# A change to a kernel

A Trainium2 kernel in Tile. Each change is traced through the code before it is run; then its result is given, and at the end why.

## The inputs

From the reference program:

~~~python
D_MODEL = 2048
BATCH = 1
SEQ = 256
DEPTH = 1
CHUNK = 64
Q_BLOCK = 128
RET_HEADS = D_MODEL // 256
RET_DK = 128
RET_DV = 128
RET_QK = RET_HEADS * RET_DK
RET_WIDTH = RET_HEADS * RET_DV
MLA_HEADS = D_MODEL // 256
MLA_NOPE = 128
MLA_ROPE = 64
MLA_DV = 128
MLA_Q_RANK = 768
MLA_KV_RANK = 512
MLA_WIDTH = MLA_HEADS * MLA_DV
MIX_WIDTH = RET_WIDTH + MLA_WIDTH
IN_SIZES = (RET_QK, RET_QK, RET_WIDTH, RET_WIDTH, MLA_Q_RANK, MLA_KV_RANK, MLA_ROPE)
IN_WIDTH = RET_QK * 2 + RET_WIDTH * 2 + MLA_Q_RANK + MLA_KV_RANK + MLA_ROPE
D_FF = 4 * D_MODEL
ROPE_BASE = 10000.0
EPS = 1e-5
DEEPNORM_ALPHA = (2.0 * DEPTH) ** 0.25
DEEPNORM_BETA = (8.0 * DEPTH) ** -0.25
kernel_name = 'hymba_retention_mla_deepnorm_block'
_drawn_inputs = setup_inputs
def setup_inputs(seed: int = 0) -> dict:
    key = jax.random.key(seed)
    ks = jax.random.split(key, 16)
    f32 = jnp.float32
    x = jax.random.normal(ks[0], (BATCH, SEQ, D_MODEL), f32)
    offset = jax.random.randint(ks[1], (BATCH, 1), 0, 1024, dtype=jnp.int32)
    positions = offset + jnp.arange(SEQ, dtype=jnp.int32)[None, :]
    col_scale = jnp.concatenate([
        jnp.ones((2 * RET_QK,), f32),
        jnp.full((RET_WIDTH,), DEEPNORM_BETA, f32),
        jnp.ones((IN_WIDTH - 2 * RET_QK - RET_WIDTH,), f32)])
    w_in = jax.random.normal(ks[2], (DEPTH, D_MODEL, IN_WIDTH), f32) * (D_MODEL ** -0.5) * col_scale
    q_norm_g = 1.0 + 0.02 * jax.random.normal(ks[3], (DEPTH, MLA_Q_RANK), f32)
    w_uq = jax.random.normal(ks[4], (DEPTH, MLA_Q_RANK, MLA_HEADS * (MLA_NOPE + MLA_ROPE)), f32) * (MLA_Q_RANK ** -0.5)
    kv_norm_g = 1.0 + 0.02 * jax.random.normal(ks[5], (DEPTH, MLA_KV_RANK), f32)
    w_uk = jax.random.normal(ks[6], (DEPTH, MLA_KV_RANK, MLA_HEADS * MLA_NOPE), f32) * (MLA_KV_RANK ** -0.5)
    w_uv = jax.random.normal(ks[7], (DEPTH, MLA_KV_RANK, MLA_HEADS * MLA_DV), f32) * (MLA_KV_RANK ** -0.5) * DEEPNORM_BETA
    ret_gn_g = 1.0 + 0.02 * jax.random.normal(ks[8], (DEPTH, RET_WIDTH), f32)
    w_out = jax.random.normal(ks[9], (DEPTH, MIX_WIDTH, D_MODEL), f32) * (MIX_WIDTH ** -0.5) * DEEPNORM_BETA
    ln1_g = 1.0 + 0.02 * jax.random.normal(ks[10], (DEPTH, D_MODEL), f32)
    ln1_b = 0.02 * jax.random.normal(ks[11], (DEPTH, D_MODEL), f32)
    w_up = jax.random.normal(ks[12], (DEPTH, D_MODEL, D_FF), f32) * (D_MODEL ** -0.5) * DEEPNORM_BETA
    w_down = jax.random.normal(ks[13], (DEPTH, D_FF, D_MODEL), f32) * (D_FF ** -0.5) * DEEPNORM_BETA
    ln2_g = 1.0 + 0.02 * jax.random.normal(ks[14], (DEPTH, D_MODEL), f32)
    ln2_b = 0.02 * jax.random.normal(ks[15], (DEPTH, D_MODEL), f32)
    return {'x': x, 'positions': positions, 'w_in': w_in, 'q_norm_g': q_norm_g, 'w_uq': w_uq,
            'kv_norm_g': kv_norm_g, 'w_uk': w_uk, 'w_uv': w_uv, 'ret_gn_g': ret_gn_g,
            'w_out': w_out, 'ln1_g': ln1_g, 'ln1_b': ln1_b, 'w_up': w_up, 'w_down': w_down,
            'ln2_g': ln2_g, 'ln2_b': ln2_b}
def setup_inputs(seed=0):
    import zlib
    import numpy as np
    out = dict(_drawn_inputs(seed))
    spreads = {}
    factors = {'q_norm_g': 8.0,
     'kv_norm_g': 8.0,
     'ret_gn_g': 34.695,
     'ln1_g': 7.81,
     'ln1_b': 7.878,
     'ln2_g': 7.739,
     'ln2_b': 7.648}
    for name, (base, spread) in spreads.items():
        noise = np.random.default_rng([zlib.crc32(name.encode()), seed]).standard_normal(out[name].shape)
        drawn = base * np.exp(spread * noise) if base else spread * noise
        out[name] = __import__('jax').numpy.asarray(drawn.astype(out[name].dtype))
    for name, factor in factors.items():
        out[name] = (out[name] * factor).astype(out[name].dtype)
    return out
~~~

## The kernel

This version passes the check below. Parts that the changes do not touch are left out, as marked.

~~~python
from contextlib import ExitStack
import numpy as np
import concourse.bass as bass
import concourse.tile as tile
from concourse import mybir
from concourse._compat import with_exitstack
F32 = mybir.dt.float32
F32R = mybir.dt.float32r
I32 = mybir.dt.int32
AF = mybir.ActivationFunctionType
ALU = mybir.AluOpType
P = 128
D = 2048
S = 256
KT = D // P
CHUNK = 64
H = 8
# ... lines 18 to 21 left out
NMLA = 1344
MAGIC = 12582912.0
TWO_PI = 6.283185307179586
C1 = 6.28125
C2 = float(np.float32(round((TWO_PI - C1) * 2 ** 17) / 2 ** 17))
C3 = float(np.float32(round((TWO_PI - C1 - C2) * 2 ** 26) / 2 ** 26))
C4 = float(np.float32(TWO_PI - C1 - C2 - C3))
HALF_PI = 1.5707963267948966
PI_LO = 3.1415925
NRAW = 3
ORDER = (tuple(range(16)), (14, 15, 11, 12, 13) + tuple(range(11)))
# ... lines 33 to 39 stand in the diff
LATE_AT = 5
# ... lines 41 to 46 stand in the diff
STAGE_AT = 24
NSLOT = 5
X_AFTER = {0: (1, 1), 1: (2, 2), 3: (4, 4), 6: (8, 4), 10: (12, 4)}
class Cols:
    def __init__(self, pieces, width):
        self.pieces = pieces
        self.width = width
    def __getitem__(self, key):
        i, a = divmod(key[1].start, self.width)
        return self.pieces[i][:, a:a + key[1].stop - key[1].start]
class Job:
    def __init__(self, load, pieces, slotted):
        self.load = load
        self.pieces = pieces
        self.slotted = slotted
        self.slots = None
        self.left = None
        self.seven = False
        self.held = False
        self.hi = []
        self.lo = []
        self.raw = None
# ... lines 69 to 90 left out
):
    nc = tc.nc
    ctx.enter_context(tc.manual_schedule())
    stat = ctx.enter_context(tc.tile_pool(name="stat", bufs=2))
    const = ctx.enter_context(tc.tile_pool(name="const", bufs=1))
    slab = ctx.enter_context(tc.tile_pool(name="slab", bufs=3))
    mid = ctx.enter_context(tc.tile_pool(name="mid", bufs=1))
    wraw = ctx.enter_context(tc.tile_pool(name="wraw", bufs=NRAW))
    wsp = ctx.enter_context(tc.tile_pool(name="wsp", bufs=NSLOT))
    work_cm = tc.tile_pool(name="work", bufs=1)
    work = work_cm.__enter__()
# ... lines 102 to 104 left out
    def bank(name):
        return psum.tile([P, 512], F32, tag="wk", name=name)
    jobs = []
    holders = []
    state = {"dma": 0, "job": 0, "unit": 0}
    def load_ahead(upto):
        raws = sum(j.raw_user for j in jobs[:upto]) + NRAW
        while state["dma"] < len(jobs):
            job = jobs[state["dma"]]
            if job.raw_user and sum(j.raw_user for j in jobs[:state["dma"] + 1]) > raws:
                break
            job.load()
            state["dma"] += 1
    def left(job):
        if job.left is None:
            job.left = list(range(len(job.pieces)))
            if job.slots is None:
                job.slots = [i if job.slotted else None for i in job.left]
        return job.left
    def next_piece(force):
        while state["job"] < len(jobs) and not left(jobs[state["job"]]):
            state["job"] += 1
        if state["job"] == len(jobs):
            return False
        job = jobs[state["job"]]
        if job.held:
            return False
        load_ahead(state["job"])
# ... lines 133 to 141 stand in the diff
        job.left.remove(i)
        if job.slots[i] is not None:
            holders.append(job.free[job.slots[i]])
        job.pieces[i]()
        return True
    def use(job, n=None):
        while any(n is None or i < n for i in left(job)):
            next_piece(True)
        return Cols(job.hi, job.width), Cols(job.lo, job.width)
    def use_slot(job, w):
        while any(job.slots[i] == w for i in left(job)):
            next_piece(True)
    def free(job, pieces=None):
        for i, f in enumerate(job.free):
            if pieces is None or i in pieces:
                f[0] = True
    def raw_tile(job, name):
        job.raw = wraw.tile([P, 2048], F32, tag="raw", name=name)
        return job.raw
    def weights(src, n, name, into=None, width=1024, cuts=None):
        job = Job(None, [], into is None)
        job.width = width
        spans = list(zip(cuts, cuts[1:])) if cuts else [(0, n)]
        def load():
            raw = raw_tile(job, f"raw_{name}")
            for i, (a, b) in enumerate(spans):
                (nc.scalar if name == "mla0" and i == 0 else nc.sync).dma_start(raw[:, a:b], src[:, a:b])
        def piece(i):
            a, m = i * width, min(width, n - i * width)
            if into is None:
                hi = wsp.tile([P, 1024], F32R, tag="hi", name=f"hi_{name}_{i}")
                lo = wsp.tile([P, 1024], F32R, tag="lo", name=f"lo_{name}_{i}")
            else:
                hi, lo = into(i)
            job.hi.append(hi)
            job.lo.append(lo)
            for o, e in spans if cuts else ((a, a + m),):
                o, e = max(o, a) - a, min(e, a + m) - a
                if o < e:
                    r = job.raw[:, a + o:a + e]
                    nc.scalar.copy(hi[:, o:e], r)
                    nc.vector.tensor_sub(lo[:, o:e], r, hi[:, o:e].bitcast(F32))
        job.load = load
        job.pieces = [lambda i=i: piece(i) for i in range((n + width - 1) // width)]
        job.free = [[False] for _ in job.pieces]
        jobs.append(job)
        return job
    def other(load, pieces):
        job = Job(None, pieces, False)
        job.load = lambda: load(job)
        job.free = []
        jobs.append(job)
        return job
    side = []
    def unit(pieces=2):
        state["unit"] += 1
        for g in list(side):
            if next(g, "end") == "end":
                side.remove(g)
        for _ in range(pieces):
            if not next_piece(False):
                break
# ... lines 204 to 209 stand in the diff
        def piece():
            v = xraw[:, k0 * S:(k0 + n) * S].rearrange("p (k t) -> p k t", k=n)
            nc.vector.tensor_copy(xhl[:, k0:k0 + n, 0:S], v)
            nc.vector.tensor_sub(xhl[:, k0:k0 + n, S:], v, xhl[:, k0:k0 + n, 0:S].bitcast(F32))
        other(load, [piece]).raw_user = False
    ident = const.tile([P, P], F32, name="ident")
    mask = const.tile([P, P], F32, name="mask")
    invf = const.tile([P, 96], F32, name="invf")
    gn = const.tile([P, 50], F32, name="gn")
# ... lines 219 to 221 left out
    cos = const.tile([P, 2, 96], F32, name="cos")
    sin = const.tile([P, 2, 96], F32, name="sin")
    warm = const.tile([P, P], F32, name="warm")
    identr = const.tile([P, P], F32R, name="identr")
    def constants():
        for dst, src in ((pos_i, pos), (ident, small[:, 0:128]), (mask, small[:, 128:256]),
# ... lines 228 to 233 left out
        ang = work.tile([P, 2, 96], F32, tag="q2", name="ang", bufs=2)
        kk = work.tile([P, 2, 96], F32, tag="t2", name="kk")
        for tb in range(2):
# ... lines 237 to 251 left out
        t = stat.tile([P, 4], F32, tag="rs", name="rs")
        nc.vector.tensor_scalar(t[:, :n], src, EPS, None, op0=ALU.add)
        nc.gpsimd.tensor_tensor(dst, t[:, :n], mhalf[:, :n], op=ALU.pow)
    def rot(dst1, dst2, raw, cs, sn, n, w):
        c = cs.unsqueeze(1).broadcast_to([P, 2 * n, w])
        s = sn.unsqueeze(1).broadcast_to([P, 2 * n, w])
        v = raw.rearrange("p (a w) -> p a w", w=w)
        t = work.tile([P, 512], F32, tag="t2", name="t2")
        t = t[:, 0:2 * n * w].rearrange("p (a w) -> p a w", w=w)
        nc.vector.tensor_mul(t, v, s)
        nc.vector.tensor_mul(v, v, c)
        nc.vector.tensor_sub(dst1, v[:, 0:n], t[:, n:2 * n])
        nc.vector.tensor_add(dst2, v[:, n:2 * n], t[:, 0:n])
    def xstat(accs, steps, widths, first, last, tb, banks=None):
        for i, (hl, kt, hi, lo, off) in enumerate(steps):
            h = hl[:, kt, tb * P:(tb + 1) * P]
            l = hl[:, kt, S + tb * P:S + (tb + 1) * P]
            for x_part, w_part, fst, lst in ((h, hi, True, False), (h, lo, False, False), (l, hi, False, True)):
                a = off
                for j, w in enumerate(widths):
                    if banks is None or j in banks:
                        nc.tensor.matmul(accs[j][:, :w], x_part, w_part[:, a:a + w],
# ... lines 274 to 331 stand in the diff
        nc.vector.tensor_sub(st[:, 1], st[:, 0], r0[:, 0:P])
        nc.vector.tensor_sub(st[:, 2], r0[:, 0:P], r0[:, P:])
        nc.vector.tensor_sub(st[:, 3], r1[:, 0:P], st[:, 1])
        nc.scalar.copy(v[:, :, 0], st)
        return lambda: nc.vector.tensor_sub(v[:, :, 1], st, v[:, :, 0].bitcast(F32))
    def weights_pair(name, load, half, columns, sums=None, seven=False, into=None):
        job = Job(None, [], into is None or None in into)
        def shaped(t, like):
            return t if len(like.shape) == 2 else t.rearrange("p (f c) -> p f c", c=P)
        def split(i, src, n=1024):
            if into is None or into[i] is None:
                hi = wsp.tile([P, 1024], F32R, tag="hi", name=f"hi_{name}_{i}")
                lo = wsp.tile([P, 1024], F32R, tag="lo", name=f"lo_{name}_{i}")
            else:
                o = into[i] * 2048
                hi, lo = extra["sx"][:, o:o + 1024], extra["sx"][:, o + 1024:o + 2048]
            job.hi[i] = hi
            job.lo[i] = lo
            h, l = shaped(hi[:, 0:n], src), shaped(lo[:, 0:n], src)
            nc.scalar.copy(h, src)
            nc.vector.tensor_sub(l, src, h.bitcast(F32))
        def token_part():
            if sums:
                job.rest = sums()
        def first():
            a, b, t13 = columns(job, extra["t13"])
            nc.vector.tensor_sub(t13, a, b)
            if sums:
                job.rest()
        def second():
            b12, b22 = half(job, 0, 4, 8), half(job, 1, 4, 8)
            nc.vector.tensor_sub(b12, b22, shaped(extra["t13"][:, 0:512], b22))
        def third():
            b21 = half(job, 1, 0, 4)
            nc.vector.tensor_sub(shaped(extra["t4"], b21), b21, half(job, 0, 4, 8))
        job.load = lambda: load(job)
        job.seven = seven
        if not seven:
            job.pieces = [lambda e=e: split(e, half(job, e, 0, 8)) for e in range(2)]
            job.slots = [e if into is None or into[e] is None else None for e in range(2)]
        else:
            parts = {"s0": token_part, "s1": first, "s2": second, "s3": third,
                     "w0": lambda: split(0, half(job, 1, 0, 8)), "w1": lambda: split(1, half(job, 0, 0, 8)),
                     "w2": lambda: split(2, extra["t13"]), "w3": lambda: split(3, extra["t4"], 512)}
            job.pieces = [parts[p] for p in SEVEN_PARTS]
            job.slots = [int(p[1]) if p[0] == "w" else None for p in SEVEN_PARTS]
        job.hi, job.lo = [None] * 4, [None] * 4
# ... lines 379 to 384 stand in the diff
            nc.sync.dma_start(raw.rearrange("p (f c) -> p f c", f=8),
                              w_up[8 * b:8 * b + 8, :, kp * 256:(kp + 1) * 256].rearrange("f p c -> p f c"))
        def half(job, e, i, j):
            return job.raw.rearrange("p (f e c) -> p f e c", f=8, e=2)[:, i:j, e]
        def columns(job, t):
            v = job.raw.rearrange("p (f e c) -> p f e c", f=8, e=2)
            return (v[:, 4:8].rearrange("p f e c -> p e f c"), v[:, :, 0].rearrange("p (j f) c -> p j f c", j=2),
                    t.rearrange("p (j f c) -> p j f c", j=2, c=P))
        return weights_pair(f"wu{b}_{kp}", load, half, columns, None, kp in UP_SEVEN[b])
    def down_pair(p, pair, into=None, seven=None):
        def load(job):
            raw = raw_tile(job, f"raw_wd{p}_{pair}")
            nc.sync.dma_start(raw.rearrange("p (e c) -> p e c", e=2),
                              w_down[2 * pair:2 * pair + 2, :, p * 1024:(p + 1) * 1024].rearrange("e p c -> p e c"))
        def half(job, e, i, j):
            return job.raw[:, e * 1024 + i * P:e * 1024 + j * P]
        def sums():
            k = 2 * pair
            r0, r1 = (rr[k // 32][:, k % 32 + e] for e in range(2))
            st = spare_flat[:, seven * 512:(seven + 1) * 512].rearrange("p (i c) -> p i c", i=4)
            return token_sums(r0, r1, st, sums_of(seven, pair))
        def columns(job, t):
# ... lines 407 to 414 stand in the diff
    NFT = 8
    j_up = [weights(w_up[ft], 2048, f"wu{ft}") for ft in range(NFT)]
    j_block = [None]
    for b in range(1, 8):
        j_block.append([])
        for kp in range(8):
            j_block[b].append(up_pair(b, kp))
            if (b, kp) == X1_AT[0]:
                x1_job(0)
    pairs = [[2 * b + i for b in ORDER[p] for i in range(2)] for p in range(2)]
    j_down = [{}, {}]
    for p in range(2):
        for n, pair in enumerate(pairs[p]):
            if p == 1 and n == X1_AT[1]:
                x1_job(1)
            if p == 0 or n < 32 - NHELD:
                j_down[p][pair] = down_pair(p, pair, None, SEVEN[p].index(n) % 2 if n in SEVEN[p] else None)
# ... lines 432 to 452 left out
    for kt in range(KT):
        hi, lo = use(j_mla[kt])
        last = kt == KT - 1
        if kt < 2:
            for fst, lst, w_part, halves in ((True, False, hi, (0, S)), (False, True, lo, (0,))):
                for j, w in enumerate(MW):
                    for tb in range(2):
                        for o in halves:
                            nc.tensor.matmul(am[tb][j][:, :w], xhl[:, kt, o + tb * P:o + (tb + 1) * P],
                                             w_part[:, j * 512:j * 512 + w],
                                             start=kt == 0 and fst and o == 0, stop=False)
        if kt >= 2:
            order = [(some, tb) for some in (((0, 1), (2,)) if kt % 2 == 0 else ((2,), (0, 1))) for tb in range(2)]
            for some, tb in sorted(order, key=lambda o: o[1]) if last else order:
                xstat(am[tb], [(xhl, kt, hi, lo, 0)], MW, False, last, tb, banks=some)
        for tb in range(2):
            if last:
                cp = nc.scalar.copy if tb == 0 else nc.vector.tensor_copy
                for b, w in enumerate(MW):
                    cp(lat[:, tb, b * 512:b * 512 + w], am[tb][b][:, :w])
# ... lines 473 to 478 stand in the diff
        mvs = []
        for tb in range(2):
            st = stat.tile([P, 5, 6], F32, tag="st", name="st")
            for g in range(5):
                nc.vector.bn_stats(st[:, g], lat[:, tb, g * 256:(g + 1) * 256])
            rot(kz[:, tb, 0, 0:32].unsqueeze(1), kz[:, tb, 0, 32:64].unsqueeze(1),
                lat[:, tb, 1280:1344], cos[:, tb, 64:96], sin[:, tb, 64:96], 1, 32)
            nc.vector.tensor_copy(kz[:, tb, 1, 64:128], kz[:, tb, 0, 0:64])
            mv = stat.tile([P, 2, 2], F32, tag="mv", name="mv")
            nc.vector.bn_aggr(mv[:, 0], st[:, 0:3])
            nc.vector.bn_aggr(mv[:, 1], st[:, 3:5])
            mvs.append(mv)
            yield
        rss = []
        for tb in range(2):
# ... lines 494 to 497 left out
            rs = stat.tile([P, 2], F32, tag="rstd2", name="rstd2")
# ... lines 499 to 501 left out
        for tb in range(2):
# ... lines 503 to 505 left out
        pk = bank("pk")
        for c in range(2):
            for tb in range(2):
                nc.tensor.transpose(pk[:, c * S + tb * P:c * S + (tb + 1) * P], kz[:, tb, c], ident)
        nc.scalar.copy(krT, pk.rearrange("p (c t) -> p c t", c=2))
        yield
        for kp in range(5):
            pt = bank(f"lt{kp}")
            for j in range(2):
                for tb in range(2):
                    nc.tensor.transpose(pt[:, j * S + tb * P: j * S + (tb + 1) * P],
                                        lat[:, tb, (2 * kp + j) * P:(2 * kp + j + 1) * P], ident)
            for j in range(2):
                k = 2 * kp + j
                g = gn[:, GQ + k:GQ + k + 1]
                nc.scalar.activation(lhl[:, k, 0:S], pt[:, j * S:(j + 1) * S], AF.Copy, scale=g)
                nc.vector.scalar_tensor_tensor(lhl[:, k, S:], pt[:, j * S:(j + 1) * S], g,
# ... lines 523 to 556 stand in the diff
        yield
        yield
        qkT, sTs = [], []
        def transposes(j):
            pt = bank(f"pt{c}{j}")
            for i in range(2):
                for tb in range(2):
                    nc.tensor.transpose(pt[:, i * S + tb * P:i * S + (tb + 1) * P],
                                        qk[tb][:, 2 * i + j].rearrange("p a w -> p (a w)"), ident)
            t = work.tile([P, 512], F32, tag="q2", name="qkT", bufs=2)
            nc.scalar.copy(t, pt)
            qkT.append(t)
        def scores(j):
            t = qkT[j]
            ps = bank(f"ps{c}{j}")
            nc.tensor.matmul(ps[:, 0:256], t[:, 256:384], t[:, 0:256], start=True, stop=True)
            nc.tensor.matmul(ps[:, 256:384], t[:, 384:512], t[:, 128:256], start=True, stop=True)
            sT = work.tile([P, 384], F32, tag="at", name="sT", bufs=2)
# ... lines 575 to 596 left out
        st = stat.tile([P, 5, 6], F32, tag="st", name="st")
# ... lines 598 to 602 left out
        rs = stat.tile([P, 4], F32, tag="rstd4", name="rstd4")
# ... lines 604 to 625 left out
    def q_rope(pq):
        raw = knT.rearrange("p h t -> p (h t)")[:, 0:1024].rearrange("p (b c) -> p b c", b=2)
        rqo = knT.rearrange("p h t -> p (h t)")[:, 1024:2048].rearrange("p (b h a w) -> p b h a w", b=2, h=8, a=2)
        for tb in range(2):
            nc.scalar.copy(raw[:, tb], pq[tb][0])
        for tb in range(2):
# ... lines 632 to 644 left out
    for g in range(2):
        hi, lo = use(j_qr[g])
        for tb in range(2):
# ... lines 648 to 653 left out
    for g in range(2):
        hi, lo = use(j_uv[g])
        for tb in range(2):
            xstat(pv[tb], [(lhl, 6 + 2 * g + j, hi, lo, j * 1024) for j in range(2)], (512, 512),
                  g == 0, g == 1, tb)
            if g == 1:
                for j in range(2):
                    nc.scalar.copy(vv[:, tb, j * 512:(j + 1) * 512], pv[tb][j])
            if tb == 1:
                free(j_uv[g])
            unit()
    def wstat_hi(pb, hl, k0, ks, hi, off, first, last=False):
        for i in ks:
            a = off + i * P
            nc.tensor.matmul(pb, hi[:, a:a + P], hl[:, k0 + i], start=first and i == ks[0],
                             stop=last and i == ks[-1])
    def wstat_lo(pb, hl, k0, ks, lo, off, last):
        for i in ks:
# ... lines 672 to 679 stand in the diff
        for dst, k0, n, off, pb in parts:
            wstat_lo(pb, lhl, k0, range(n), lo, off, True)
            nc.scalar.copy(dst[:, h], pb[:, S:])
            nc.vector.tensor_add(dst[:, h], dst[:, h], pb[:, 0:S])
        free(j_qk[h])
        unit()
    att = mid.tile([P, 4, 384], F32, tag="mid", name="att")
    def mla_attn(h):
        ps = bank(f"pms{h}")
        kr = krT[:, h % 2]
        for tb, lo_, hi_ in ((0, 0, 128), (1, 128, 384)):
# ... lines 691 to 702 left out
        sums = stat.tile([P, 2], F32, tag="sums", name="sums")
        nc.scalar.activation(sm[:, 0:128], ps[:, 0:128], AF.Exp, bias=mx[:, 0:1], scale=SCALE,
                             accum_out=sums[:, 0:1])
        nc.scalar.activation(sm[:, 128:384], ps[:, 128:384], AF.Exp, bias=mx[:, 1:2], scale=SCALE,
                             accum_out=sums[:, 1:2])
        nc.vector.reciprocal(sums, sums)
        nc.vector.tensor_scalar(sm[:, 0:128], sm[:, 0:128], sums[:, 0:1], None, op0=ALU.mult)
        nc.vector.tensor_scalar(sm[:, 128:384], sm[:, 128:384], sums[:, 1:2], None, op0=ALU.mult)
        yield
        yield
        pt = bank(f"pmt{h}")
        for i in range(3):
            nc.tensor.transpose(pt[:, i * P:(i + 1) * P], sm[:, i * P:(i + 1) * P], ident)
        pT = att[:, 2 + h % 2]
        nc.scalar.copy(pT, pt[:, 0:384])
        yield
        po = bank(f"pmo{h}")
        nc.tensor.matmul(po[:, 0:256], vv[:, 0, h * P:(h + 1) * P], pT[:, 0:256], start=True, stop=False)
        nc.tensor.matmul(po[:, 128:256], vv[:, 1, h * P:(h + 1) * P], pT[:, 256:384], start=False, stop=True)
        nc.scalar.copy(mix[:, H + h, 0:S], po[:, 0:S])
        nc.vector.tensor_sub(mix[:, H + h, S:], po[:, 0:S], mix[:, H + h, 0:S].bitcast(F32))
# ... lines 724 to 731 stand in the diff
    xt = xm[:, 0:2 * D].rearrange("p (b c) -> p b c", b=2)
    spare_flat = xm[:, 2 * D:]
    spare = spare_flat.rearrange("p (b i c) -> p b i c", b=2, i=4)
    nc.sync.dma_start(xt, x)
    st1 = [stat.tile([P, 4, 6], F32, tag=f"ln{tb}", name=f"ln{tb}", bufs=1) for tb in range(2)]
    def residual(tb, j, pb, st, scaled=False):
        c = xt[:, tb, j * 512:(j + 1) * 512]
        if scaled:
            nc.vector.tensor_add(c, c, pb)
        else:
            nc.vector.scalar_tensor_tensor(c, c, ALPHA, pb, op0=ALU.mult, op1=ALU.add)
        nc.vector.bn_stats(st[:, j], c)
    def out_steps(half, i):
        kp = (i + H // 2) % (KT // 2)
        hi, lo = use(j_out[half][i])
        return [(mix, 2 * kp + j, hi, lo, j * 1024) for j in range(2)]
    for half in range(2):
        ao = [[acc(f"o{half}{tb}{j}") for j in range(2)] for tb in range(2)]
        for i in range(KT // 2 - 3 * half):
            if half == 1 and i == 0:
                assert not side
                work_cm.__exit__(None, None, None)
                work = ctx.enter_context(tc.tile_pool(name="work2", bufs=1))
            steps = out_steps(half, i)
# ... lines 756 to 772 left out
    x1hl = slab.tile([P, KT, 512], F32R, tag="slab", name="x1hl")
# ... lines 774 to 802 left out
    def up_half(tb, ks, fts=range(NSPLIT)):
        t = slice(tb * P, (tb + 1) * P)
        for ft in fts:
            if ft == len(first_pb):
                first_pb.append(acc(f"up{ft}"))
            hi, lo = use(j_up[ft], (ks[-1] + 8) // 8)
            pb = first_pb[ft].rearrange("p (a t) -> p a t", a=2)
# ... lines 810 to 813 left out
    def up_lo(ks, fts=range(NSPLIT)):
        for ft in fts:
            hi, lo = use(j_up[ft], (ks[-1] + 8) // 8)
# ... lines 817 to 819 left out
    def out_bank(tb, j, part=slice(0, 6), last=True):
# ... lines 821 to 902 left out
    rr = [slab.tile([P, 32, S], F32, tag="slab", name=f"rr{i}") for i in range(2)]
# ... lines 904 to 913 left out
            t = work.tile([P, 4, 512], F32R, tag="big", name="rhl", bufs=2)
# ... lines 915 to 923 left out
    extra["t13"] = work.tile([P, 1024], F32, tag="xf", name="t13")
# ... lines 925 to 927 left out
        t = work.tile([P, 2048], F32R, tag="big", name=f"us{i}", bufs=2)
        up_sums += [sums_view(t[:, a:a + 1024]) for a in (0, 1024)]
    rest = []
    def pair_sums(i):
# ... lines 932 to 934 left out
        st = spare_flat[:, 512:].rearrange("p (i c) -> p i c", i=4)
# ... lines 936 to 942 left out
    for ft in range(NSPLIT, NFT):
        hi, lo = use(j_up[ft])
        if ft > NSPLIT:
            pb = acc(f"up{ft}") if ft % 2 else bank(f"up{ft}")
        else:
            pb = first_pb[ft]
        for p in range(ft == NSPLIT, 2):
# ... lines 950 to 953 left out
            if p == 1:
                wstat_hi(pb, x1hl, 0, ks, hi, 0, False, True)
            free(j_up[ft], (p,))
            if p == 1:
                up_evac(ft, pb)
                if rest:
                    rest.pop()()
                if 0 <= ft - 3 < 3:
                    pair_sums(UP_PAIRS.index(FIRST_SUMS[ft - 3]))
            unit()
    gathered = [rr[1][:, 24 + 2 * i:26 + 2 * i].rearrange("p f t -> p (f t)") for i in range(4)]
    def pair_products(job, x, k, cb, first, last, done=None):
        for e in range(2):
            use_slot(job, e)
            hi, lo = Cols(job.hi, 1024), Cols(job.lo, 1024)
            for tb in range(2):
                xstat(cb[tb], [(x, k + e, hi, lo, e * 1024)], (512, 512), first and e == 0, last and e == 1, tb)
                if tb == 1:
                    free(job, (e,))
# ... lines 973 to 996 stand in the diff
        nc.scalar.copy(g[1], mb[1])
        yield
        nc.vector.tensor_add(g[1], g[1], g[0])
        nc.scalar.copy(g[3], mb[2])
        nc.scalar.copy(g[2], mb[3])
        yield
        nc.vector.tensor_add(g[2], g[2], g[1])
        nc.vector.tensor_add(g[1], g[1], g[3])
        yield
        nc.vector.tensor_add(g[3], g[3], g[2])
    def up_finish(b, cb, tag, seven):
        r = rr[b // 4][:, b % 4 * 8:b % 4 * 8 + 8]
        own = r.rearrange("p f t -> p (f t)")
        for i in range(4):
            g, pb = gathered[i], cb[i // 2][i % 2]
            if not seven:
                nc.scalar.copy(g, pb)
# ... lines 1014 to 1022 left out
        for _ in range(UP_WAIT):
# ... lines 1024 to 1042 left out
    for b in range(1, 8):
        tag, other_tag = (bank, acc) if b % 2 else (acc, bank)
        cb = [[tag(f"u{b}{tb}{j}") for j in range(2)] for tb in range(2)]
        mb = None
        for n in range(8):
# ... lines 1048 to 1054 left out
            if n in UP_SEVEN[b]:
                if mb is None:
                    mb = [other_tag(f"v{b}{j}") for j in range(4)]
                last = n == UP_SEVEN[b][-1]
# ... lines 1059 to 1063 left out
    extra["sx"] = slab.tile([P, 8192], F32R, tag="slab", name="sx")
# ... lines 1065 to 1069 left out
    def add_sums(p, mb):
        p1, p6, p5, p7 = mb
# ... lines 1072 to 1099 left out
        for tb in range(2):
# ... lines 1101 to 1103 left out
    for p in range(2):
        cb = [[(acc, bank)[p](f"d{p}{tb}{j}") for j in range(2)] for tb in range(2)]
        mb = None
        for n, pair in enumerate(pairs[p][:32 if p == 0 else 32 - NHELD]):
# ... lines 1108 to 1116 left out
            if n in SEVEN[p]:
                if mb is None:
                    mb = [(bank, acc)[p](f"s{p}{j}") for j in range(4)]
# ... lines 1120 to 1127 left out
    for pair in pairs[1][32 - NHELD:]:
        hi, lo = use(j_down[1][pair])
# ... lines 1130 to 1132 left out
    def down_bank(tb, j, part=slice(0, 8)):
# ... lines 1134 to 1152 left out
    last = acc("last")
# ... lines 1154 to 1169 left out
    nc.tensor.matmul(last, scaled, col(1, 2), start=False, stop=False)
# ... lines 1171 to 1185 left out
def _layouts(inp):
# ... lines 1187 to 1198 left out
        for half in range(2):
# ... lines 1200 to 1210 left out
    qk = np.concatenate([uq[..., :P].transpose(2, 1, 0, 3), uk.transpose(2, 1, 0, 3)], axis=2)
    r["w_qk"] = np.ascontiguousarray(qk.reshape(H, P, 1280))
    qr = uq[..., P:].reshape(6, P, H, 2, 32).transpose(0, 1, 3, 2, 4).reshape(2, 3, P, 512)
# ... lines 1214 to 1241 left out
def kernel(**inputs):
# ... lines 1243 to 1247 left out
    for name in _ORDER:
        arr = r[name]
        arrays[f"in_{name}"] = arr
        args.append(nc.dram_tensor(f"in_{name}", arr.shape, mybir.dt.from_np(arr.dtype), kind="ExternalInput").ap())
    args.append(nc.dram_tensor("out_0", (S, D), F32, kind="ExternalOutput").ap())
# ... lines 1253 to 1256 left out
~~~

## The check

Each version is built for the chip and then run in the instruction-level simulator with its race detector on. The run must end, and the outputs must be finite and agree with the reference within bounds. A version can fail by a data race, a semaphore race, a deadlock, NaN or inf, wrong values, a read of memory that it has not written, or a refusal by the build. The simulator fills memory that was never written with NaN and refuses most reads of bytes that still belong to an earlier tile. Tile gives a tile its slot at its first write; tiles of one tag take their slots in the order in which the code first writes them, while other ready work may be reordered; a deadlock over slots is found when the kernel is built.

## Change 1, to the kernel above

~~~diff
--- before.py
+++ after.py
@@ -33,7 +33,6 @@
 SEVEN = ((4, 7, 9, 12, 14, 17, 19, 22, 25, 27), (2, 4, 7, 9, 12, 14, 17, 19, 22))
 STORED = (12, 9, 22, 25, 4, 7)
 SEVEN_PARTS = ('s0', 's1', 'w0', 's2', 'w2', 's3', 'w1', 'w3')
-AHEAD = False
 X1_AT = ((1, 2), 16)
 UP_STEP = 1
 FIRST_SUMS = (3, 5, 6)
@@ -41,6 +40,10 @@
 UP_HOLD = 1
 HOLD_STEP = 0
 UP_WAIT = 1
+RET_SEVEN = ((), (1, 2, 4, 5), (), ())
+RET_ROWS = (14, 12, 6, 4)
+RET_FREE_AT = 3
+RET_SUMS_AT = 4
 UP_PAIRS = (2, 3, 5, 6)
 UP_SEVEN = ((), (3, 5)) + 6 * (UP_PAIRS,)
 NHELD = 4
@@ -133,9 +136,6 @@
         i = job.left[0]
         if job.slots[i] is not None and not force and len(holders) >= NSLOT and not holders[-NSLOT][0]:
             loose = [p for p in job.left if job.slots[p] is None]
-            if AHEAD and not job.seven and state["job"] + 1 < state["dma"]:
-                job = jobs[state["job"] + 1]
-                loose = [p for p in left(job) if job.slots[p] is None] if job.seven and not job.held else []
             if not loose:
                 return False
             i = loose[0]
@@ -204,6 +204,7 @@
     xhl = slab.tile([P, KT, 512], F32R, tag="slab", name="xhl")
     ml = slab.tile([P, 8192], F32, tag="slab", name="ml")
     xraw = ml[:, 0:KT * S]
+    mix = slab.tile([P, KT, 512], F32R, tag="slab", name="mix")
     def x_job(k0, n):
         def load(job):
             nc.sync.dma_start(xraw[:, k0 * S:(k0 + n) * S], x_t[:, k0 * S:(k0 + n) * S])
@@ -274,58 +275,6 @@
                                          start=first and fst and i == 0,
                                          stop=last and lst and i == len(steps) - 1)
                     a += w
-    x_job(0, 1)
-    j_mla, j_ret, j_out = [], [], []
-    for k in range(KT):
-        j_mla.append(weights(w_mla[k], NMLA, f"mla{k}", cuts=(0, 512, 1024, NMLA) if k < 2 else None))
-        if k in X_AFTER:
-            x_job(*X_AFTER[k])
-    def ret_jobs(c):
-        j_ret.append([weights(w_ret[c, kp], 2048, f"ret{c}_{kp}") for kp in range(KT // 2)])
-    ret_jobs(0)
-    j_qr = [weights(w_qr[g], 1536, f"qr{g}") for g in range(2)]
-    j_uv = [weights(w_uv[g], 2048, f"uv{g}") for g in range(2)]
-    j_qk = [weights(w_qk[h], 1280, f"qk{h}") for h in range(H)]
-    for c in range(1, 4):
-        ret_jobs(c)
-    staged = {}
-    def staged_out(i):
-        def into(j):
-            if i == 0:
-                t = work.tile([P, 2048], F32R, tag="big", name=f"wsx{j}", bufs=2)
-                return t[:, 0:1024], t[:, 1024:2048]
-            if "out" not in staged:
-                staged["out"] = slab.tile([P, 8192], F32R, tag="slab", name="wst")
-            o = (2 * i - 2 + j) * 2048
-            return staged["out"][:, o:o + 1024], staged["out"][:, o + 1024:o + 2048]
-        return into
-    for half in range(2):
-        row = []
-        for i in range(KT // 2):
-            kp = (i + H // 2) % (KT // 2)
-            n = i - (KT // 2 - 3)
-            row.append(weights(w_out[half, kp], 2048, f"wo{half}{kp}",
-                               into=staged_out(n) if half and n >= 0 else None))
-        j_out.append(row)
-    norm_rows = {}
-    def row_job(i):
-        def load(job):
-            norm_rows[i] = raw_tile(job, f"row{i}")
-            nc.sync.dma_start(norm_rows[i], ln_rows[i:i + 1].partition_broadcast(P))
-        other(load, [])
-    def x1_job(half):
-        a = half * 1024
-        rows = []
-        def load(job):
-            rows.append(raw_tile(job, f"x1row{half}"))
-            for i in range(2):
-                nc.sync.dma_start(rows[0][:, i * 1024:(i + 1) * 1024],
-                                  ln_rows[i:i + 1, a:a + 1024].partition_broadcast(P))
-        def piece(i, tb):
-            c = xt[:, tb, a:a + 1024]
-            op = nc.vector.tensor_mul if i == 0 else nc.vector.tensor_add
-            op(c, c, rows[0][:, i * 1024:(i + 1) * 1024])
-        other(load, [lambda i=i, tb=tb: piece(i, tb) for i in range(2) for tb in range(2)])
     extra = {}
     def token_sums(r0, r1, st, v):
         nc.vector.tensor_add(st[:, 0], r0[:, P:], r1[:, P:])
@@ -379,6 +328,106 @@
         job.free = [[False] for _ in range(4 if seven else 2)]
         jobs.append(job)
         return job
+    def sums_view(t):
+        return t.rearrange("p (i h c) -> p i h c", i=4, h=2)
+    def seven_products(job, x, k, sums, cb, mb, first, last, done=None):
+        for a, w, o, pb, alone in ((("x", 1, 0), 0, 0, cb[0][0], False), (("s", 3), 0, 512, cb[0][1], False),
+                                   (("s", 0), 2, 0, mb[2], True), (("s", 2), 2, 512, mb[3], True),
+                                   (("x", 0, 0), 1, 0, mb[0], True), (("s", 1), 1, 512, mb[1], True),
+                                   (("x", 1, 1), 3, 0, cb[1][0], False)):
+            use_slot(job, w)
+            if a[0] == "x":
+                h, l = (x[:, k + a[1], i * S + a[2] * P:i * S + (a[2] + 1) * P] for i in range(2))
+            else:
+                h, l = (sums[:, a[1], i] for i in range(2))
+            hi, lo = job.hi[w][:, o:o + 512], job.lo[w][:, o:o + 512]
+            for x_part, w_part, fst, lst in ((h, hi, True, False), (h, lo, False, False), (l, hi, False, True)):
+                nc.tensor.matmul(pb, x_part, w_part, start=alone and first and fst, stop=alone and last and lst)
+            if o or w == 3:
+                free(job, (w,))
+                if done and w == 1:
+                    side.append(done)
+                unit()
+    x_job(0, 1)
+    j_mla, j_ret, j_out = [], [], []
+    for k in range(KT):
+        j_mla.append(weights(w_mla[k], NMLA, f"mla{k}", cuts=(0, 512, 1024, NMLA) if k < 2 else None))
+        if k in X_AFTER:
+            x_job(*X_AFTER[k])
+    def half_pair(name, src, seven):
+        def load(job):
+            nc.sync.dma_start(raw_tile(job, f"raw_{name}"), src)
+        def half(job, e, i, j):
+            return job.raw[:, e * 1024 + i * P:e * 1024 + j * P]
+        def columns(job, t):
+            return (job.raw.rearrange("p (e j c) -> p e j c", e=2, j=2)[:, :, 1],
+                    job.raw[:, 0:1024].rearrange("p (j c) -> p j c", j=2), t.rearrange("p (j c) -> p j c", j=2))
+        return weights_pair(name, load, half, columns, None, seven)
+    def ret_jobs(c):
+        j_ret.append([half_pair(f"ret{c}_{kp}", w_ret[c, kp], kp in RET_SEVEN[c]) for kp in range(KT // 2)])
+        for kp in RET_SEVEN[c][:1]:
+            j_ret[c][kp].held = True
+    ret_pairs = sorted({kp for some in RET_SEVEN for kp in some})
+    def ret_sums(kp):
+        k = RET_ROWS[ret_pairs.index(kp)]
+        return sums_view(mix[:, k:k + 2].rearrange("p k t -> p (k t)"))
+    def ret_token_sums():
+        for kp in ret_pairs:
+            st = work.tile([P, 4, P], F32, tag="qk", name="st", bufs=2)
+            r0, r1 = (xraw[:, k * S:(k + 1) * S] for k in (2 * kp, 2 * kp + 1))
+            v = ret_sums(kp)
+            nc.vector.tensor_add(st[:, 0], r0[:, P:], r1[:, P:])
+            nc.vector.tensor_sub(st[:, 2], r0[:, 0:P], r0[:, P:])
+            nc.vector.tensor_sub(st[:, 1], st[:, 0], r0[:, 0:P])
+            nc.vector.tensor_sub(st[:, 3], r1[:, 0:P], st[:, 1])
+            yield
+            nc.scalar.copy(v[:, :, 0], st)
+            yield
+            nc.vector.tensor_sub(v[:, :, 1], st, v[:, :, 0].bitcast(F32))
+    ret_jobs(0)
+    j_qr = [weights(w_qr[g], 1536, f"qr{g}") for g in range(2)]
+    j_uv = [weights(w_uv[g], 2048, f"uv{g}") for g in range(2)]
+    j_qk = [weights(w_qk[h], 1280, f"qk{h}") for h in range(H)]
+    for c in range(1, 4):
+        ret_jobs(c)
+    staged = {}
+    def staged_out(i):
+        def into(j):
+            if i == 0:
+                t = work.tile([P, 2048], F32R, tag="big", name=f"wsx{j}", bufs=2)
+                return t[:, 0:1024], t[:, 1024:2048]
+            if "out" not in staged:
+                staged["out"] = slab.tile([P, 8192], F32R, tag="slab", name="wst")
+            o = (2 * i - 2 + j) * 2048
+            return staged["out"][:, o:o + 1024], staged["out"][:, o + 1024:o + 2048]
+        return into
+    for half in range(2):
+        row = []
+        for i in range(KT // 2):
+            kp = (i + H // 2) % (KT // 2)
+            n = i - (KT // 2 - 3)
+            row.append(weights(w_out[half, kp], 2048, f"wo{half}{kp}",
+                               into=staged_out(n) if half and n >= 0 else None))
+        j_out.append(row)
+    norm_rows = {}
+    def row_job(i):
+        def load(job):
+            norm_rows[i] = raw_tile(job, f"row{i}")
+            nc.sync.dma_start(norm_rows[i], ln_rows[i:i + 1].partition_broadcast(P))
+        other(load, [])
+    def x1_job(half):
+        a = half * 1024
+        rows = []
+        def load(job):
+            rows.append(raw_tile(job, f"x1row{half}"))
+            for i in range(2):
+                nc.sync.dma_start(rows[0][:, i * 1024:(i + 1) * 1024],
+                                  ln_rows[i:i + 1, a:a + 1024].partition_broadcast(P))
+        def piece(i, tb):
+            c = xt[:, tb, a:a + 1024]
+            op = nc.vector.tensor_mul if i == 0 else nc.vector.tensor_add
+            op(c, c, rows[0][:, i * 1024:(i + 1) * 1024])
+        other(load, [lambda i=i, tb=tb: piece(i, tb) for i in range(2) for tb in range(2)])
     def up_pair(b, kp):
         def load(job):
             raw = raw_tile(job, f"raw_wu{b}_{kp}")
@@ -407,8 +456,6 @@
             return (job.raw.rearrange("p (e j c) -> p e j c", e=2, j=2)[:, :, 1],
                     job.raw[:, 0:1024].rearrange("p (j c) -> p j c", j=2), t.rearrange("p (j c) -> p j c", j=2))
         return weights_pair(f"wd{p}_{pair}", load, half, columns, None if seven is None or p == 1 and pair in STORED else sums, seven is not None, into)
-    def sums_view(t):
-        return t.rearrange("p (i h c) -> p i h c", i=4, h=2)
     def sums_of(q, pair):
         q = 2 + STORED.index(pair) if pair in STORED else q
         return sums_view(extra["sx"][:, q * 1024:(q + 1) * 1024])
@@ -473,6 +520,8 @@
         free(j_mla[kt])
         if kt == 5:
             side.append(constants())
+        if kt == RET_SUMS_AT:
+            side.append(ret_token_sums())
         unit(3)
     lhl = mid.tile([P, 10, 512], F32R, tag="mid", name="lhl")
     def latent_norm():
@@ -523,34 +572,75 @@
                                                lhl[:, k, 0:S].bitcast(F32), op0=ALU.mult, op1=ALU.subtract)
             yield
     side.append(latent_norm())
-    mix = slab.tile([P, KT, 512], F32R, tag="slab", name="mix")
     def ret_proj(c, attn):
         ac = [[acc(f"r{c}_{tb}{j}") for j in range(2)] for tb in range(2)]
+        pre = []
+        mb = None
+        seven = RET_SEVEN[c]
         for kp in range(KT // 2):
-            hi, lo = use(j_ret[c][kp])
-            steps = [(xhl, 2 * kp + j, hi, lo, j * 1024) for j in range(2)]
+            job = j_ret[c][kp]
+            if kp in seven:
+                if mb is None:
+                    mb = [bank(f"rs{c}_{j}") for j in range(4)]
+                seven_products(job, xhl, 2 * kp, ret_sums(kp), ac, mb, kp == seven[0], kp == seven[-1],
+                               ret_gather(c, mb, pre) if kp == seven[-1] else None)
+                continue
             for tb in range(2):
+                hi, lo = use(job)
+                steps = [(xhl, 2 * kp + j, hi, lo, j * 1024) for j in range(2)]
                 xstat(ac[tb], steps, (512, 512), kp == 0, kp == KT // 2 - 1, tb)
                 if tb == 1:
-                    free(j_ret[c][kp])
+                    free(job)
                 if tb == 0 and kp == KT // 2 - 1:
-                    side.append(attn(c, ac))
+                    side.insert(0, attn(c, ac, pre))
                 unit()
-    def ret_attn(c, ac):
+    def ret_gather(c, mb, pre):
+        p1, p6, p5, p7 = mb
+        raws = [work.tile([P, 512], F32, tag="q2", name="qkr", bufs=2) for _ in range(2)]
+        vg = work.tile([P, 2, 512], F32, tag="vg", name="vg")
+        pre += [raws, vg]
+        nc.scalar.copy(raws[0], p1)
+        yield
+        nc.vector.tensor_add(raws[1], raws[0], p6)
+        nc.vector.tensor_add(vg[:, 0], raws[1], p5)
+        yield
+        nc.vector.tensor_add(raws[1], raws[1], p7)
+        nc.vector.tensor_add(vg[:, 1], raws[1], p5)
+        pre.append(True)
+        yield
+        if c == 1:
+            side.append(mla_heads())
+    def ret_attn(c, ac, pre):
         dc = ml[:, 7680:8192].rearrange("p (h q) -> p h q", h=2)
         nc.sync.dma_start(dc, dec[:, 2 * c:2 * c + 2])
         qk = []
-        vg = work.tile([P, 2, 512], F32, tag="vg", name="vg")
-        raws = []
-        for tb in range(2):
-            raw = work.tile([P, 512], F32, tag="q2", name="qkr", bufs=2)
-            nc.scalar.copy(raw, ac[tb][0])
-            nc.scalar.copy(vg[:, tb], ac[tb][1])
-            raws.append(raw)
+        while RET_SEVEN[c] and len(pre) < 3:
             yield
+        if not pre:
+            pre = ([work.tile([P, 512], F32, tag="q2", name="qkr", bufs=2) for _ in range(2)],
+                   work.tile([P, 2, 512], F32, tag="vg", name="vg"))
+        raws, vg = pre[:2]
+        def take(tb):
+            if RET_SEVEN[c]:
+                nc.vector.tensor_add(raws[tb], raws[tb], ac[tb][0])
+                nc.vector.tensor_add(vg[:, tb], vg[:, tb], ac[tb][1])
+            else:
+                nc.scalar.copy(raws[tb], ac[tb][0])
+                nc.scalar.copy(vg[:, tb], ac[tb][1])
+        def turn(tb):
             o = work.tile([P, 4, 2, 64], F32, tag="qk", name="qk", bufs=2)
-            rot(o[:, :, 0], o[:, :, 1], raw, cos[:, tb, 0:64], sin[:, tb, 0:64], 4, 64)
+            rot(o[:, :, 0], o[:, :, 1], raws[tb], cos[:, tb, 0:64], sin[:, tb, 0:64], 4, 64)
             qk.append(o)
+        take(0)
+        yield
+        if RET_SEVEN[c]:
+            take(1)
+            turn(0)
+        else:
+            turn(0)
+            take(1)
+        yield
+        turn(1)
         yield
         sg = vg[:, :, 256:512]
         nc.scalar.activation(sg, sg, AF.Silu)
@@ -672,8 +762,12 @@
             a = off + i * P
             nc.tensor.matmul(pb[:, 0:S], lo[:, a:a + P], hl[:, k0 + i, 0:S], start=False,
                              stop=last and i == ks[-1])
+    extra["t13"] = work.tile([P, 1024], F32, tag="t13", name="rt13")
     for h in range(H):
         hi, lo = use(j_qk[h])
+        if h == RET_FREE_AT:
+            extra["t4"] = work.tile([P, 512], F32, tag="qk", name="rt4", bufs=2)
+            j_ret[1][RET_SEVEN[1][0]].held = False
         parts = [(dst, k0, n, off, bank(f"pu{h}_{k0}")) for dst, k0, n, off in ((qnT, 0, 6, 0), (knT, 6, 4, 768))]
         for dst, k0, n, off, pb in parts:
             wstat_hi(pb, lhl, k0, range(n), hi, off, True)
@@ -724,8 +818,6 @@
     def mla_heads():
         for h in range(H):
             yield from mla_attn(h)
-            yield
-    side.append(mla_heads())
     for c in range(1, 4):
         ret_proj(c, ret_attn)
     xm = mid.tile([P, 5120], F32, tag="mid", name="xm")
@@ -973,24 +1065,6 @@
                 elif done and e == 1:
                     side.append(done)
                 unit()
-    def seven_products(job, x, k, sums, cb, mb, first, last, done=None):
-        for a, w, o, pb, alone in ((("x", 1, 0), 0, 0, cb[0][0], False), (("s", 3), 0, 512, cb[0][1], False),
-                                   (("s", 0), 2, 0, mb[2], True), (("s", 2), 2, 512, mb[3], True),
-                                   (("x", 0, 0), 1, 0, mb[0], True), (("s", 1), 1, 512, mb[1], True),
-                                   (("x", 1, 1), 3, 0, cb[1][0], False)):
-            use_slot(job, w)
-            if a[0] == "x":
-                h, l = (x[:, k + a[1], i * S + a[2] * P:i * S + (a[2] + 1) * P] for i in range(2))
-            else:
-                h, l = (sums[:, a[1], i] for i in range(2))
-            hi, lo = job.hi[w][:, o:o + 512], job.lo[w][:, o:o + 512]
-            for x_part, w_part, fst, lst in ((h, hi, True, False), (h, lo, False, False), (l, hi, False, True)):
-                nc.tensor.matmul(pb, x_part, w_part, start=alone and first and fst, stop=alone and last and lst)
-            if o or w == 3:
-                free(job, (w,))
-                if done and w == 1:
-                    side.append(done)
-                unit()
     def up_gather(mb):
         g = gathered
         nc.scalar.copy(g[0], mb[0])
~~~

### Trace

1. Hunks in order.
 - Constants: `AHEAD` goes; `RET_SEVEN = ((), (1, 2, 4, 5), (), ())`, `RET_ROWS`, `RET_FREE_AT`, `RET_SUMS_AT` come.
 - `next_piece`: the `AHEAD` branch goes.
 - `mix` (tag `slab`, bufs 3) is created before the x jobs.
 - Job creation and `seven_products` move; `half_pair` replaces `weights` for `w_ret`; `ret_token_sums` writes `mix` rows.
 - `kt == 4` appends `ret_token_sums()`.
 - `ret_proj`, `ret_gather`, `ret_attn`: four `wk` banks `mb`, tags `q2` and `vg`.
 - `rt13` (new tag `t13`) and `rt4` (tag `qk`); a hold is released at h == 3.
 - `mla_heads` loses its trailing yield and starts from `ret_gather`.

2. `AHEAD` was False, so its branch never ran. The name is absent from the remaining printed lines.

3. Slab slots: first writes are `xhl` and `ml` (in some order), then `mix`. Three tiles fit three slots, and `x1hl` is later, as before.

4. Are the x rows in `xraw` when the sums read them? One unit runs per kt, and the generator yields twice per pair. At kt=4 pair 1 reads rows 2,3; at kt=6 pair 2 reads 4,5; at kt=8 pair 4 reads 8,9; at kt=10 pair 5 reads 10,11; its last subtraction is at kt=12. `X_AFTER` puts `(2, 2)` after mla1, `(4, 4)` after mla3 and `(8, 4)` after mla6. `use(j_mla[kt])` drains every earlier job, so rows 8 to 11 are loaded by kt=7. The first visible writes to `lat` come at kt=15. The address of `lat` is left out, but this order is safe even if it overlaps `xraw`.

5. Sums layout: `mix[:, k:k + 2]` is 2×512 = 1024 values, viewed as 4×2×128. `st` is 4×128, with four `st` tiles over two `qk` slots, each finished before the tile two later. The formulas equal `token_sums`: st1 = st0 − r0a, st3 = r1a − st1. Outputs are F32R through ScalarE and VectorE in SBUF, and every matmul operand is written first.

6. Does anything overwrite rows 4–7 and 12–15 before their products? Rows 12–15 are MLA heads 4–7, from `mix[:, H + h, ...]`. `mla_heads` is appended only at the end of `ret_gather`, after all four pairs' sum products. The retention writes to `mix` are left out; at two heads per c, rows 4–7 belong to c=2 and c=3, later still.

7. Weight layout: `half_pair` uses e*1024 + column, which is what `xstat` uses with `j * 1024`, and its `columns` matches `down_pair`. `sums=None` makes `token_part` empty, and `first` skips `job.rest`. `use(job)` reads `job.width`, which printed `weights_pair` never sets. Is that an attribute error? Lines 69 to 90 are left out; `raw_user`, also unset there, needs a default in the same place, so a default width is plausible but not shown.

8. Can a loose piece run before a waiting slot piece and spoil it? If `w0` waits, `s2` may run. `s2` writes B12 in half 0, while `w0` reads half 1. `s3` writes `t4` only. `w1` reads half 0 and must see B12 after `s2`; `s2` precedes it in the list and is loose. The next job starts only when the list is empty, so `t13` is not retaken early in program order.

9. Hold: `j_ret[1][1].held` is set. `next_piece(True)` on a held job would spin, but before h=3 only `j_qk[h]` and older jobs are used, and all stand earlier in the list. At h=3 `extra["t4"]` is set before the release, and `extra["t13"]` before the loop. `rt4` holds one of two `qk` slots. Its last reader is ret1_5's `w3`, traced by kp=5 at the latest; c=1 first needs `o` tiles at kp=7. No slot cycle there.

10. PSUM flags: for c=1, kp=0 opens all `ac` through `xstat` with start, and kp=7 closes them. In `seven_products`, `alone` is False for `cb`, so kp=1's products do not clear. Each `mb` bank starts at kp=1 and stops at kp=5, all 512 columns. One group per bank, so the clearing rule on the Trainium skill's page "PSUM — Partial Sum Buffer" is respected.

11. Gather algebra against `up_gather`: raws[0]=p1; vg0=p1+p6+p5; raws[1]=p1+p6+p7; vg1=p1+p6+p7+p5. These equal g0, g1, g2, g3 for outputs 00, 01, 10, 11, and `take` adds `ac[tb][0]` and `ac[tb][1]` accordingly. Each VectorE add has one PSUM input, which that page allows.

12. Timing of `pre`: in kp=5, after `w` 1, `done` is appended and a unit runs step 1. The `w` 3 unit runs step 2, kp=6 tb0 step 3 (pre reaches 3 entries), and kp=6 tb1 step 4 appends `mla_heads`. At kp=7 tb0 `ret_attn` finds three entries and takes `ac[0]`, complete for tb 0; the tb1 unit takes `ac[1]`, after its matmuls. For other c, `pre` is rebound to fresh tiles and the steps match the old order.

13. `mb` presumably needs all four `wk` banks; the pool line is left out. Does another generator ask for a bank meanwhile? MLA is deferred. `ret_attn(0)` gets 2 units in `ret_proj(0)`, 4 in uv, 8 in the qk loop, 2 in ret1 kp=0 and some in the hidden qr loop: at least 16. In the old code c=3's attention had to finish in about as many units before the output projection read its rows. The exact yields are hidden, but the margin looks sufficient.

14. `xm` shares tag `mid`, bufs 1, with `att`, and its DMA follows the c loop directly. An `mla_heads` still running would use `att` after `xm`'s first write and could close a cycle. Units available: 2 at c=1 kp=7, 16 for c=2, 16 for c=3, giving 34. With y yields per head and the trailing yield gone, the last work is step 8y+1. Three yields are printed, giving 25; one hidden yield gives 33, which fits; two give 41, which does not. Lines 691 to 702 hide this. The old code, with 48 units and 8(y+1) steps, bounds y only at 5. With y=4 the old trailing yield would need 40, over 34, so its removal is consistent with y=4. Nothing printed shows a misfit.

15. Space: `t13` adds 4 KiB to `work`. Lines that might hold other tags of that pool are left out, so the total cannot be formed with certainty. `work2` must hold two 8 KiB `big` tiles and a 4 KiB `xf`, while the visible old tags of `work` (`q2` 4, `t2` 2, `qk` 4, `vg` 4, `at` 3) come to 17 KiB.

16. Weighing: no printed line shows a fault. The remaining risks are the MLA step count against `xm` (deadlock) and hidden space. The riskiest new access is the sums parked in `mix` rows 12–15, closed by `if c == 1: side.append(mla_heads())` after the gather. The forecast is that the version passes.

Verdict before the run: it passes the check (chance of passing: 77 in 100).

### Result

The version passed the check. It also gave the right result on a Trainium2 chip.

## Why change 1 passed

A near version read memory that it had not written, or went out of bounds:

~~~text
RuntimeError: Attempt to read data for sbuf tensor vg_1847 (id: 303) accessed memory that's potentially conflicting with
  - vg_1029 (line 619, id: 171)
~~~

From that version to this one:

~~~diff
--- before.py
+++ after.py
@@ -41,6 +41,6 @@
 HOLD_STEP = 0
 UP_WAIT = 1
-RET_SEVEN = ((), (1, 3, 4, 6), (), ())
-RET_ROWS = (14, 12, 6, 4, 10, 8)
+RET_SEVEN = ((), (1, 2, 4, 5), (), ())
+RET_ROWS = (14, 12, 6, 4)
 RET_FREE_AT = 3
 RET_SUMS_AT = 4
@@ -606,6 +606,6 @@
         yield
         nc.vector.tensor_add(raws[1], raws[1], p7)
-        yield
         nc.vector.tensor_add(vg[:, 1], raws[1], p5)
+        pre.append(True)
         yield
         if c == 1:
@@ -615,8 +615,10 @@
         nc.sync.dma_start(dc, dec[:, 2 * c:2 * c + 2])
         qk = []
+        while RET_SEVEN[c] and len(pre) < 3:
+            yield
         if not pre:
             pre = ([work.tile([P, 512], F32, tag="q2", name="qkr", bufs=2) for _ in range(2)],
                    work.tile([P, 2, 512], F32, tag="vg", name="vg"))
-        raws, vg = pre
+        raws, vg = pre[:2]
         def take(tb):
             if RET_SEVEN[c]:
~~~

The easiest place to break is `take(1)`, where `nc.vector.tensor_add(vg[:, tb], vg[:, tb], ac[tb][1])` reads `vg[:, 1]`, which for c=1 only `ret_gather` writes beforehand. `side.insert(0, attn(c, ac, pre))` puts attention ahead of the gather inside each unit.

In the near version the last seven-product pair is kp=6. Its two last units run gather steps 1 and 2. At kp=7 tb 0, attention runs `take(0)`, then the gather adds `p7` and yields. At tb 1, attention runs `take(1)` before the gather has issued `nc.vector.tensor_add(vg[:, 1], raws[1], p5)`. That half of the new `vg` still holds the earlier tile's bytes, which is the message: `vg_1847` against `vg_1029`, likely the c=0 tile.

Here `RET_SEVEN` ends at 5, so `vg[:, 1]` is written at kp=6 tb 0, one kp before attention exists. `pre.append(True)` after that write and `while RET_SEVEN[c] and len(pre) < 3:` state the same order. By the count the loop never waits here, so either remedy alone would put this write before this read; whether the kernel would pass with only one of them was not run. The rule, a tile's bytes must be written in program order before a VectorE add like this one reads them, comes from the code order and the message.

The trace in hindsight. Step 12 decided it: its unit count (steps 1 and 2 in kp=5, step 3 at kp=6 tb 0, step 4 at tb 1, attention at kp=7) is exactly what the near version lacked. Step 16 nevertheless named the sums in `mix` as the riskiest access, not `vg[:, 1]`.

Steps 7, 13, 14 and 15 rested on left-out lines. The pass settles that the width exists, that banks and space suffice, and that the MLA steps close no cycle with `xm`; that they fit the 34 units, with at most 4 yields per head, is inferred, since lines 691 to 702 are left out. Step 7 could have leaned on the printed `hi, lo = use(j_down[1][pair])`, whose job likely comes from `down_pair` and so from `weights_pair`, though the line that creates it is left out.

To carry over. When a change splits a tile's filling and its consumption between two generators stepped by one list, count each unit from the last producer trip, with the list order, and check that every slice is written before the consumer's first read.
